# A change to a kernel

A Trainium2 kernel in Tile. Each change is traced through the code before it is run; then its result is given, and at the end why.

## The inputs

From the reference program:

~~~python
D_MODEL = 1024
BATCH = 1
SEQ = 1024
DEPTH = 1
N_HEADS_A = 4
HEAD_DIM_A = 64
W_A = N_HEADS_A * 2 * HEAD_DIM_A
N_HEADS_B = 4
HEAD_DIM_B = D_MODEL // 8
W_B = N_HEADS_B * HEAD_DIM_B
CONV_W = 4
Q_BLOCK = 128
MLSTM_CHUNK = 64
EPS = 1e-6
N_IN = 4 * W_A + 5 * W_B + 2 * N_HEADS_B + 2 * D_MODEL
kernel_name = "hybrid_diffattn_mlstm_gated_merge"
_drawn_inputs = setup_inputs
def setup_inputs(seed: int = 0) -> dict:
    key = jax.random.key(seed)
    ks = jax.random.split(key, 14)
    nrm = jax.random.normal
    x = nrm(ks[0], (BATCH, SEQ, D_MODEL), jnp.float32)
    norm_pre = 1.0 + 0.05 * nrm(ks[1], (DEPTH, D_MODEL), jnp.float32)
    norm_post = 1.0 + 0.05 * nrm(ks[2], (DEPTH, D_MODEL), jnp.float32)
    w_in = nrm(ks[3], (DEPTH, D_MODEL, N_IN), jnp.float32) * D_MODEL ** -0.5
    b_i = 0.1 * nrm(ks[4], (DEPTH, N_HEADS_B), jnp.float32)
    b_f = jnp.linspace(3.0, 6.0, N_HEADS_B, dtype=jnp.float32)[None, :] + 0.01 * nrm(ks[5], (DEPTH, N_HEADS_B), jnp.float32)
    b_if = jnp.concatenate([b_i, b_f], axis=-1)
    conv_qk = nrm(ks[6], (DEPTH, CONV_W, 2 * W_B), jnp.float32) * CONV_W ** -0.5
    lambda_qk = 0.1 * nrm(ks[7], (DEPTH, 4, HEAD_DIM_A), jnp.float32)
    norm_a = 1.0 + 0.05 * nrm(ks[8], (DEPTH, W_A), jnp.float32)
    norm_b = 1.0 + 0.05 * nrm(ks[9], (DEPTH, W_B), jnp.float32)
    w_a = nrm(ks[10], (DEPTH, W_A, D_MODEL), jnp.float32) * W_A ** -0.5
    w_b = nrm(ks[11], (DEPTH, W_B, D_MODEL), jnp.float32) * W_B ** -0.5
    w_out = nrm(ks[12], (DEPTH, D_MODEL, D_MODEL), jnp.float32) * D_MODEL ** -0.5
    return {"x": x, "norm_pre": norm_pre, "norm_post": norm_post, "w_in": w_in,
            "b_if": b_if, "conv_qk": conv_qk, "lambda_qk": lambda_qk,
            "norm_a": norm_a, "norm_b": norm_b, "w_a": w_a, "w_b": w_b, "w_out": w_out}
def setup_inputs(seed=0):
    import zlib
    import numpy as np
    out = dict(_drawn_inputs(seed))
    spreads = {}
    factors = {}
    for name, (base, spread) in spreads.items():
        noise = np.random.default_rng([zlib.crc32(name.encode()), seed]).standard_normal(out[name].shape)
        drawn = base * np.exp(spread * noise) if base else spread * noise
        out[name] = __import__('jax').numpy.asarray(drawn.astype(out[name].dtype))
    for name, factor in factors.items():
        out[name] = (out[name] * factor).astype(out[name].dtype)
    return out
~~~

## The kernel

This version passes the check below.

~~~python
import math
from contextlib import ExitStack
import concourse.bass as bass
import concourse.tile as tile
from concourse import mybir
from concourse._compat import with_exitstack
from concourse.masks import make_identity
F32 = mybir.dt.float32
F32R = mybir.dt.float32r
AF = mybir.ActivationFunctionType
ALU = mybir.AluOpType
PSUM = bass.MemoryType.PSUM
DRAM = bass.MemoryType.DRAM
P = 128
S = 1024
D = 1024
KT = D // P
NT = S // P
EPS = 1e-6
LAM_INIT = 0.8 - 0.6 * math.exp(-0.3 * 0)
NEG = -1.0e30
QA, KA, VA, ZA = 0, 512, 1024, 1536
QB, KB, VB, OB, ZB = 2048, 2560, 3072, 3584, 4096
GATES, GA, GB = 4608, 4616, 5640
NG = 8
CW = 264
WARM = 15
FB = 3
FW = (1.0, 0.6, 1.3, 1.0)
GB_AT = ((), (0, 1), (2, 3), (4, 5, 6, 7))
SUPPLY = (41.0, 51.0, 51.0, 51.0)
@with_exitstack
def kernel_body(
    ctx: ExitStack,
    tc: tile.TileContext,
    x: bass.AP,
    norm_pre: bass.AP,
    norm_post: bass.AP,
    w_in: bass.AP,
    b_if: bass.AP,
    conv_qk: bass.AP,
    lambda_qk: bass.AP,
    norm_a: bass.AP,
    norm_b: bass.AP,
    w_a: bass.AP,
    w_b: bass.AP,
    w_out: bass.AP,
    out: bass.AP,
):
    nc = tc.nc
    cp = ctx.enter_context(tc.tile_pool(name="cp", bufs=1))
    hp = ctx.enter_context(tc.tile_pool(name="hp", bufs=1))
    wp = ctx.enter_context(tc.tile_pool(name="wp", bufs=3))
    pp = ctx.enter_context(tc.tile_pool(name="pp", bufs=4))
    tp = ctx.enter_context(tc.tile_pool(name="tp", bufs=1))
    sp = ctx.enter_context(tc.tile_pool(name="sp", bufs=2))
    dp = ctx.enter_context(tc.tile_pool(name="dp", bufs=1, space=DRAM))
    ps_acc = ctx.enter_context(tc.tile_pool(name="ps_acc", bufs=3, space=PSUM))
    ps_s = ctx.enter_context(tc.tile_pool(name="ps_s", bufs=1, space=PSUM))
    ps_m = ctx.enter_context(tc.tile_pool(name="ps_m", bufs=3, space=PSUM))
    w_in_v = w_in[0].rearrange("(k p) n -> p k n", p=P)
    w_a_v = w_a[0].rearrange("(k p) n -> p k n", p=P)
    w_b_v = w_b[0].rearrange("(k p) n -> p k n", p=P)
    w_out_v = w_out[0].rearrange("(k p) n -> p k n", p=P)
    ordered = [False]
    def pin(ins):
        if ordered[0]:
            tc.keep_in_program_order(ins)
    def mm(*args, **kw):
        pin(nc.tensor.matmul(*args, **kw))
    def tr(**kw):
        pin(nc.tensor.transpose(**kw))
    def acc(name):
        return ps_acc.tile([P, 512], F32, tag="acc", name=name)
    def misc(name):
        return ps_m.tile([P, 512], F32, tag="m", name=name)
    def drain(gen):
        for _ in gen:
            pass
    def load_raw(name, shape, parts):
        raw = wp.tile(shape, F32, tag="raw", name=f"raw_{name}", bufs=2)
        for dst, src in parts:
            nc.sync.dma_start(dst(raw), src)
        return raw
    def split_raw(name, shape, raw, pool=None, tags=("wh", "wl"), bufs=3):
        pool = wp if pool is None else pool
        hi = pool.tile(shape, F32R, tag=tags[0], name=f"wh_{name}", bufs=bufs)
        lo = pool.tile(shape, F32R, tag=tags[1], name=f"wl_{name}", bufs=bufs)
        nc.scalar.copy(hi, raw)
        nc.vector.tensor_sub(lo, raw, hi.bitcast(F32))
        return hi, lo
    def load_split(name, shape, parts, **kw):
        return split_raw(name, shape, load_raw(name, shape, parts), **kw)
    def load_cols(name, view, c0, nk=KT):
        return load_split(
            name, [P, nk, P], [(lambda r: r, view[:, :, c0 : c0 + P])]
        )
    ident = cp.tile([P, P], F32, name="ident")
    make_identity(nc, ident)
    hh = hp.tile([P, KT, S], F32R, tag="hh", name="hh")
    hl = hp.tile([P, KT, S], F32R, tag="hl", name="hl")
    x_tags = ("I", "I", "J", "H")
    x_tiles = []
    def load_x(tt):
        xt = tp.tile([P, D], F32, tag=x_tags[tt % 4], name=f"x_{tt}",
                     bufs=2 if x_tags[tt % 4] == "I" else 1)
        for n0 in range(0, D, 512 if tt == 0 else D):
            n1 = n0 + (512 if tt == 0 else D)
            nc.sync.dma_start(xt[:, n0:n1], x[0, tt * P : (tt + 1) * P, n0:n1])
        x_tiles.append(xt)
    def half_parts(chunk, half):
        ks = slice(half * 4, half * 4 + 4)
        if chunk == 0:
            return CW, [
                (lambda r: r[:, :, 0:NG], w_in_v[:, ks, GATES : GATES + NG]),
                (lambda r: r[:, :, NG:CW], w_in_v[:, ks, VB : VB + 256]),
            ]
        c0 = {1: VB + 256, 2: OB, 3: OB + 256, 4: VA, 5: VA + 256}[chunk]
        return 256, [(lambda r: r, w_in_v[:, ks, c0 : c0 + 256])]
    def load_chunk(chunk, **kw):
        raws = []
        for half in range(2):
            n, parts = half_parts(chunk, half)
            raws.append(load_raw(f"c{chunk}_{half}", [P, 4, n], parts))
        def split():
            return n, [
                split_raw(f"c{chunk}_{half}", [P, 4, n], raws[half], **kw) for half in range(2)
            ]
        return split
    ones = cp.tile([P, P], F32, name="ones")
    nc.vector.memset(ones, 1.0)
    load_x(0)
    wst = cp.tile([P, 1], F32, name="wst")
    nc.scalar.activation(wst, ones[:, 0:1], AF.Square)
    pw = ps_s.tile([P, S], F32, tag="S", name="warm")
    for _ in range(WARM):
        nc.tensor.matmul(pw[:, 0:P], ones, ones, start=True, stop=True)
    npre = tp.tile([P, D], F32, tag="N", name="npre")
    nc.sync.dma_start(npre, norm_pre[0].partition_broadcast(P))
    chunk0 = load_chunk(0)
    load_x(1)
    chunk1 = load_chunk(1, pool=tp, tags=("A", "B"), bufs=2)
    scr = tp.tile([P, S], F32, tag="L", name="scr")
    lqk, lj, rows = scr[:, 0:256], scr[:, 256:320], scr[0:40, 320:448]
    uT, muT, gwT = scr[0:32, 448:576], scr[0:32, 576:832], scr[0:64, 832:960]
    nc.sync.dma_start(rows[0:32, :], conv_qk[0].rearrange("t (b p) -> (t b) p", p=P))
    nc.sync.dma_start(rows[32:36, :], norm_a[0].rearrange("(b p) -> b p", p=P))
    nc.sync.dma_start(rows[36:40, :], norm_b[0].rearrange("(b p) -> b p", p=P))
    bif = cp.tile([P, NG], F32, name="bif")
    nc.sync.dma_start(bif, b_if[0].partition_broadcast(P))
    nc.sync.dma_start(
        lqk, lambda_qk[0].rearrange("a b -> (a b)").partition_broadcast(P)
    )
    mhalf = cp.tile([P, 8], F32, name="mhalf")
    nc.gpsimd.memset(mhalf, -0.5)
    tri = cp.tile([P, P], F32, name="tri")
    nc.gpsimd.affine_select(
        out=tri, in_=ones, pattern=[[1, P]], compare_op=ALU.is_ge, fill=0.0,
        base=0, channel_multiplier=-1,
    )
    mask = cp.tile([P, P], F32, name="mask")
    nc.gpsimd.memset(mask, 0.0)
    nc.gpsimd.affine_select(
        out=mask, in_=mask, pattern=[[1, P]], compare_op=ALU.is_ge, fill=NEG,
        base=0, channel_multiplier=-1,
    )
    def norm_tile(tt):
        xt = x_tiles[tt]
        junk = tp.tile([P, D], F32, tag="K", name=f"xj_{tt}")
        st = sp.tile([P, 3], F32, tag="xst", name=f"xst_{tt}")
        parts = ((0, 512), (512, D)) if tt == 0 else ((0, D),)
        nc.scalar.activation(
            junk[:, : parts[0][1]], xt[:, : parts[0][1]], AF.Square, accum_out=st[:, 0:1]
        )
        if tt == 0:
            nc.vector.tensor_tensor_reduce(
                out=junk[:, 512:], in0=xt[:, 512:], in1=xt[:, 512:], scale=1.0, scalar=0.0,
                op0=ALU.mult, op1=ALU.add, accum_out=st[:, 1:2],
            )
            nc.vector.tensor_add(st[:, 0:1], st[:, 0:1], st[:, 1:2])
        nc.vector.tensor_scalar(st[:, 1:2], st[:, 0:1], 1.0 / D, EPS, ALU.mult, ALU.add)
        nc.gpsimd.tensor_tensor(st[:, 2:3], st[:, 1:2], mhalf[:, 0:1], ALU.pow)
        for n0, n1 in parts:
            nc.vector.scalar_tensor_tensor(
                out=xt[:, n0:n1], in0=xt[:, n0:n1], scalar=st[:, 2:3], in1=npre[:, n0:n1],
                op0=ALU.mult, op1=ALU.mult,
            )
        for half in range(2):
            pt = misc(f"xT_{tt}_{half}")
            for j in range(4):
                tr(
                    out=pt[:, j * P : (j + 1) * P],
                    in_=xt[:, (half * 4 + j) * P : (half * 4 + j + 1) * P],
                    identity=ident,
                )
            dst = (slice(None), slice(half * 4, half * 4 + 4), slice(tt * P, (tt + 1) * P))
            src = pt.rearrange("p (k t) -> p k t", k=4)
            nc.scalar.copy(hh[dst], src)
            nc.vector.tensor_sub(hl[dst], src, hh[dst].bitcast(F32))
    def tok_mm(chunk, tt):
        n, halves = chunk
        ps = acc("tok")
        ts_ = slice(tt * P, (tt + 1) * P)
        seq = [(half, k, i) for half in range(2) for k in range(4) for i in range(3)]
        if tt == 0:
            seq.sort(key=lambda e: (e[0], e[2], e[1]))
        for n_, (half, k, i) in enumerate(seq):
            a, b = ((hh, 0), (hl, 0), (hh, 1))[i]
            mm(
                ps[:, :n], a[:, half * 4 + k, ts_], halves[half][b][:, k, :],
                start=(n_ == 0), stop=(n_ == len(seq) - 1),
            )
            if n_ % 8 == 7:
                yield 0.85
        return ps
    gt = cp.tile([P, NG, NT], F32, name="gt")
    def big(name, shape, dtype=F32):
        return pp.tile(shape, dtype, tag="p", name=name)
    vb = [big(f"vb_{i}", [P, NT, 2, P + 1]) for i in range(2)]
    so = [big(f"so_{i}", [P, NT, 2, P + 1]) for i in range(2)]
    for i in range(2):
        nc.gpsimd.memset(vb[i][:, :, :, P : P + 1], 1.0)
        nc.gpsimd.memset(so[i][:, :, :, P : P + 1], 0.0)
    def tok_pass(ch, chunk, tt):
        ps = yield from tok_mm(chunk, tt)
        src = ps[:, 0:256].rearrange("p (h e) -> p h e", h=2)
        if ch == 0:
            nc.vector.tensor_add(gt[:, :, tt], ps[:, 0:NG], bif)
            nc.vector.tensor_copy(
                vb[0][:, tt, :, 0:P], ps[:, NG:CW].rearrange("p (h e) -> p h e", h=2)
            )
        elif ch == 1:
            nc.scalar.copy(vb[1][:, tt, :, 0:P], src)
        elif ch < 4:
            nc.scalar.activation(so[ch - 2][:, tt, :, 0:P], src, AF.Tanh, scale=0.5)
        else:
            nc.scalar.copy(va[ch - 4][:, tt], src)
    norm_tile(0)
    chunk0 = chunk0()
    for tt in range(NT):
        if tt + 2 < NT:
            load_x(tt + 2)
        if tt + 1 < NT:
            norm_tile(tt + 1)
        if tt == 0:
            chunk1 = chunk1()
        drain(tok_pass(0, chunk0, tt))
        drain(tok_pass(1, chunk1, tt))
    cols = cp.tile([P, 40], F32, name="cols")
    pc = misc("rowsT")
    tr(out=pc[:, 0:40], in_=rows, identity=ident[0:40, 0:40])
    nc.vector.tensor_scalar(cols[:, 0:32], pc[:, 0:32], 0.5, None, ALU.mult)
    nc.vector.tensor_scalar(cols[:, 32:36], pc[:, 32:36], 0.5 * (1.0 - LAM_INIT), None, ALU.mult)
    nc.vector.tensor_scalar(cols[:, 36:40], pc[:, 36:40], 0.5, None, ALU.mult)
    lam_s = cp.tile([P, 4], F32, name="lam_s")
    neglam = cp.tile([P, 1], F32, name="neglam")
    for i in range(2):
        nc.vector.tensor_tensor_reduce(
            out=lj, in0=lqk[:, i * 128 : i * 128 + 64], in1=lqk[:, i * 128 + 64 : i * 128 + 128],
            scale=1.0, scalar=0.0, op0=ALU.mult, op1=ALU.add, accum_out=lam_s[:, i : i + 1],
        )
    nc.scalar.activation(lam_s[:, 2:4], lam_s[:, 0:2], AF.Exp)
    nc.vector.tensor_sub(neglam, lam_s[:, 3:4], lam_s[:, 2:3])
    nc.vector.tensor_scalar(neglam, neglam, -LAM_INIT, None, ALU.add)
    ig = gt[:, 0:4, :].rearrange("p h c -> p (h c)")
    fg = gt[:, 4:8, :].rearrange("p h c -> p (h c)")
    def g32(name, n=32):
        return cp.tile([P, n], F32, name=name)
    ga_abs, ga_y, ga_w, ga_c, lf = (g32(f"gs{i}") for i in range(5))
    nc.vector.scalar_tensor_tensor(out=ga_abs, in0=fg, scalar=-1.0, in1=fg, op0=ALU.mult, op1=ALU.max)
    nc.scalar.activation(ga_y, ga_abs, AF.Exp, scale=-1.0)
    nc.vector.tensor_scalar(ga_w, ga_y, 1.0, None, ALU.add)
    nc.scalar.activation(lf, ga_w, AF.Ln)
    nc.vector.tensor_scalar(ga_c, ga_w, -1.0, None, ALU.add)
    nc.vector.tensor_sub(ga_c, ga_y, ga_c)
    nc.vector.tensor_add(lf, lf, ga_c)
    nc.vector.scalar_tensor_tensor(out=lf, in0=fg, scalar=0.0, in1=lf, op0=ALU.min, op1=ALU.subtract)
    pb = misc("gcum")
    mm(pb[:, 0:32], tri, lf, start=True, stop=True)
    mm(pb[:, 32:64], ones, lf, start=True, stop=True)
    bb = g32("bb", 64)
    nc.vector.tensor_copy(bb, pb[:, 0:64])
    b_c, bL = bb[:, 0:32], bb[:, 32:64]
    u_c = g32("u_c")
    nc.vector.tensor_sub(u_c, ig, b_c)
    pu = misc("uT")
    tr(out=pu[0:32, 0:P], in_=u_c, identity=ident)
    nc.vector.tensor_copy(uT, pu[0:32, 0:P])
    nc.vector.tensor_tensor_scan(
        out=muT[:, 0:P], data0=uT, data1=uT, initial=-3.0e38, op0=ALU.max, op1=ALU.max
    )
    nc.vector.tensor_copy(muT[:, P : 2 * P], muT[:, P - 1 : P].to_broadcast([32, P]))
    pm = misc("mu")
    tr(out=pm[:, 0:32], in_=muT[:, 0:P], identity=ident[0:32, 0:32])
    mm(pm[:, 32:64], muT[:, P : 2 * P], ident[0:32, 0:32], start=True, stop=True)
    mend, mprev, bLmu = g32("mend"), g32("mprev"), g32("bLmu")
    nc.vector.tensor_add(bLmu, bL, pm[:, 32:64])
    for h in range(4):
        hs = slice(h * 8, h * 8 + 8)
        nc.vector.tensor_tensor_scan(
            out=mend[:, hs], data0=bL[:, hs], data1=bLmu[:, hs], initial=0.0,
            op0=ALU.add, op1=ALU.max,
        )
    mend_v = mend.rearrange("p (h c) -> p h c", h=4)
    mprev_v = mprev.rearrange("p (h c) -> p h c", h=4)
    nc.vector.memset(mprev_v[:, :, 0:1], 0.0)
    nc.vector.tensor_copy(mprev_v[:, :, 1:8], mend_v[:, :, 0:7])
    gw = g32("gw", 64)
    gexp = g32("gexp", 96)
    g_c, wi_c = gw[:, 0:32], gw[:, 32:64]
    em_c, wk_c, dec_c = gexp[:, 0:32], gexp[:, 32:64], gexp[:, 64:96]
    nc.vector.tensor_tensor(g_c, mprev, pm[:, 0:32], ALU.max)
    nc.vector.tensor_sub(wi_c, mprev, g_c)
    nc.scalar.activation(wi_c, wi_c, AF.Exp)
    nc.vector.scalar_tensor_tensor(out=em_c, in0=b_c, scalar=-1.0, in1=g_c, op0=ALU.mult, op1=ALU.subtract)
    nc.vector.tensor_sub(dec_c, bL, mend)
    nc.vector.tensor_add(wk_c, u_c, dec_c)
    nc.vector.tensor_add(dec_c, dec_c, mprev)
    nc.scalar.activation(gexp, gexp, AF.Exp)
    nc.vector.tensor_scalar(wk_c, wk_c, P ** -0.5, None, ALU.mult)
    pg = misc("gwT")
    tr(out=pg[0:64, 0:P], in_=gw, identity=ident)
    nc.vector.tensor_copy(gwT, pg[0:64, 0:P])
    gw_d = dp.tile([64, P], F32, name="gw_d")
    nc.sync.dma_start(gw_d, gwT)
    def proj_half(wt, half):
        wh, wl = wt
        ps = acc("proj")
        ts_ = slice(half * 512, half * 512 + 512)
        for k in range(KT):
            for j, (a, b) in enumerate(((wh, hh), (wh, hl), (wl, hh))):
                mm(
                    ps, a[:, k, :], b[:, k, ts_],
                    start=(k == 0 and j == 0), stop=(k == KT - 1 and j == 2),
                )
            if k % 2:
                yield 1.28
        return ps
    y_d = dp.tile([8, P, S], F32, name="y_d")
    def proj_raw(name, col, tag, pad):
        wt = load_cols(name, w_in_v, col)
        dst = tp.tile([P, S + 4], F32, tag=tag, name=f"r_{name}", bufs=2)
        if pad:
            nc.gpsimd.memset(dst[:, 0:3], 0.0)
        o = 3 if pad else 0
        for half in range(2):
            ps = yield from proj_half(wt, half)
            nc.scalar.copy(dst[:, o + half * 512 : o + half * 512 + 512], ps)
        return dst
    def qk_proj(name, qc, kc, pad, res):
        res.append((yield from proj_raw(f"q{name}", qc, "A", pad)))
        res.append((yield from proj_raw(f"k{name}", kc, "B", pad)))
    def qk_proj_b(h, res):
        return qk_proj(f"b{h}", QB + h * P, KB + h * P, True, res)
    def qk_proj_a(h, res):
        return qk_proj(f"a{h}", QA + h * P, KA + h * P, False, res)
    def gate_z(col, head, slot):
        raw, rr, ncol, yt = head
        wt = load_cols(f"z{col}", w_in_v, col)
        ths = []
        for half in range(2):
            ps = yield from proj_half(wt, half)
            th = sp.tile([P, 512], F32, tag="zt", name="zt")
            nc.scalar.activation(th, ps, AF.Tanh, scale=0.5)
            nc.vector.scalar_tensor_tensor(
                out=th, in0=th, scalar=1.0, in1=ps, op0=ALU.add, op1=ALU.mult
            )
            ths.append(th)
            if half == 1:
                continue
            for hf in range(2):
                pt = misc("yT")
                for j in range(4):
                    tr(
                        out=pt[:, j * P : (j + 1) * P], in_=raw[:, hf * 4 + j], identity=ident
                    )
                nc.scalar.activation(
                    yt[:, hf * 512 : hf * 512 + 512], pt, AF.Copy, scale=ncol
                )
        for half in range(2):
            hs = slice(half * 512, half * 512 + 512)
            nc.gpsimd.tensor_mul(yt[:, hs], yt[:, hs], ths[half])
        nc.sync.dma_start(y_d[slot], yt)
    def mlstm_head(h, pads):
        qk = []
        for i, pad in enumerate(pads):
            blk = h + 4 * i
            cv = tp.tile([P, S], F32, tag="CD"[i], name=f"cv{i}_{h}")
            nc.vector.tensor_scalar(cv, pad[:, 0:S], cols[:, blk : blk + 1], None, ALU.mult)
            for t in range(1, 4):
                nc.vector.scalar_tensor_tensor(
                    out=cv, in0=pad[:, t : t + S], scalar=cols[:, t * 8 + blk : t * 8 + blk + 1],
                    in1=cv, op0=ALU.mult, op1=ALU.add,
                )
            th = tp.tile([P, S], F32, tag="E", name=f"th{i}_{h}")
            nc.scalar.activation(th, cv, AF.Tanh)
            nc.vector.scalar_tensor_tensor(
                out=cv, in0=th, scalar=1.0, in1=cv, op0=ALU.add, op1=ALU.mult
            )
            qk.append(cv)
        qc, kc = qk
        dt_ = tp.tile([P, NT, P], F32, tag="F", name=f"dt_{h}")
        nc.sync.dma_start(
            dt_.rearrange("p c t -> p (c t)"),
            gw_d[h * 8 : h * 8 + 8, :].rearrange("a b -> (a b)").partition_broadcast(P),
        )
        qi = tp.tile([P, S], F32, tag="G", name=f"qi_{h}")
        nc.sync.dma_start(
            qi, gw_d[32 + h * 8 : 40 + h * 8, :].rearrange("a b -> (a b)").partition_broadcast(P)
        )
        nc.vector.tensor_sub(dt_, mask.unsqueeze(1).to_broadcast([P, NT, P]), dt_)
        nc.gpsimd.tensor_mul(qi, qi, qc)
        raw = tp.tile([P, NT, P + 1], F32, tag="H", name=f"raw_{h}")
        stb = sp.tile([P, 4, NT], F32, tag="stb", name=f"stb_{h}")
        cn = None
        v_h, so_h = vb[h // 2], so[h // 2]
        for c in range(NT):
            hc = h * 8 + c
            cs = slice(c * P, (c + 1) * P)
            nc.scalar.activation(dt_[:, c], dt_[:, c], AF.Exp, bias=u_c[:, hc : hc + 1])
            pst = misc("sT")
            mm(pst[:, 0:P], kc[:, cs], qc[:, cs], start=True, stop=True)
            sm = sp.tile([P, P], F32, tag="sm", name="sm")
            nc.vector.scalar_tensor_tensor(
                out=sm, in0=pst[:, 0:P], scalar=P ** -0.5, in1=dt_[:, c], op0=ALU.mult, op1=ALU.mult
            )
            pn = misc("num")
            mm(pn[:, 0 : P + 1], sm, v_h[:, c, h % 2, :], start=True, stop=(c == 0))
            if c > 0:
                mm(pn[:, 0 : P + 1], qi[:, cs], cn, start=False, stop=True)
            nc.vector.scalar_tensor_tensor(
                out=raw[:, c], in0=so_h[:, c, h % 2, :], scalar=1.0, in1=pn[:, 0 : P + 1],
                op0=ALU.add, op1=ALU.mult,
            )
            junk = sp.tile([P, P], F32, tag="junk", name="junk")
            nc.scalar.activation(junk, raw[:, c, 0:P], AF.Square, accum_out=stb[:, 1, c : c + 1])
            if c < NT - 1:
                pk = misc("kT")
                tr(out=pk[:, 0:P], in_=kc[:, cs], identity=ident)
                kw = sp.tile([P, P], F32, tag="kw", name="kw")
                nc.scalar.activation(kw, pk[:, 0:P], AF.Copy, scale=wk_c[:, hc : hc + 1])
                pu_ = misc("upd")
                mm(pu_[:, 0 : P + 1], kw, v_h[:, c, h % 2, :], start=True, stop=True)
                cn_new = sp.tile([P, P + 1], F32, tag="cn", name="cn")
                if c == 0:
                    nc.vector.tensor_copy(cn_new, pu_[:, 0 : P + 1])
                else:
                    nc.vector.scalar_tensor_tensor(
                        out=cn_new, in0=cn, scalar=dec_c[:, hc : hc + 1], in1=pu_[:, 0 : P + 1],
                        op0=ALU.mult, op1=ALU.add,
                    )
                cn = cn_new
        hs = slice(h * 8, h * 8 + 8)
        den = raw[:, :, P]
        ss, dd, rr = (stb[:, i, :] for i in range(1, 4))
        nc.vector.scalar_tensor_tensor(
            out=dd, in0=den, scalar=-1.0, in1=em_c[:, hs], op0=ALU.mult, op1=ALU.max
        )
        nc.vector.tensor_tensor(dd, dd, den, ALU.max)
        nc.vector.scalar_tensor_tensor(
            out=dd, in0=dd, scalar=4.0 * EPS, in1=dd, op0=ALU.mult, op1=ALU.mult
        )
        nc.vector.scalar_tensor_tensor(
            out=ss, in0=ss, scalar=1.0 / P, in1=dd, op0=ALU.mult, op1=ALU.add
        )
        nc.gpsimd.tensor_tensor(rr, ss, mhalf, ALU.pow)
        yt = tp.tile([P, S], F32, tag="N", name=f"yb_{h}")
        return finish_head(raw[:, :, 0:P], rr, cols[:, 36 + h : 37 + h], yt)
    def finish_head(raw, rr, ncol, yt):
        for hf in range(2):
            cs = slice(hf * 4, hf * 4 + 4)
            nc.vector.tensor_mul(
                raw[:, cs], raw[:, cs], rr[:, cs].unsqueeze(2).to_broadcast([P, 4, P])
            )
        return raw, rr, ncol, yt
    def build_gm():
        gm = tp.tile([P, S], F32, tag="L", name="gm")
        nc.gpsimd.iota(gm, pattern=[[-1, S]], base=S - P, channel_multiplier=1,
                       allow_small_or_imprecise_dtypes=True)
        nc.gpsimd.tensor_scalar(gm, gm, -2.0, 0.0, ALU.mult, ALU.add)
        nc.gpsimd.affine_select(
            out=gm, in_=gm, pattern=[[-1, S]], compare_op=ALU.is_ge, fill=-1.0e32,
            base=S - P, channel_multiplier=1,
        )
        return gm
    h0, h1 = slice(0, 64), slice(64, 128)
    def stacks(h, qk):
        qs = [tp.tile([P, S], F32R, tag="CD"[c], name=f"qs{c}_{h}") for c in range(2)]
        khh = [tp.tile([P, S], F32R, tag="EF"[c], name=f"khh{c}_{h}") for c in range(2)]
        kll = [tp.tile([P, S], F32R, tag="GH"[c], name=f"kll{c}_{h}") for c in range(2)]
        tmp = tp.tile([P, S], F32R, tag="J", name=f"qtmp_{h}")
        q, k = (t[:, 0:S] for t in qk)
        nc.scalar.copy(qs[0][h0, :], q[h0, :])
        nc.scalar.copy(tmp[h1, :], q[h1, :])
        nc.vector.tensor_sub(tmp[h0, :], q[h0, :], qs[0][h0, :].bitcast(F32))
        nc.vector.tensor_sub(qs[1][h1, :], q[h1, :], tmp[h1, :].bitcast(F32))
        nc.sync.dma_start(qs[0][h1, :].bitcast(F32), tmp[h0, :].bitcast(F32))
        nc.sync.dma_start(qs[1][h0, :].bitcast(F32), tmp[h1, :].bitcast(F32))
        for c, hr in ((0, h0), (1, h1)):
            nc.scalar.copy(khh[c][hr, :], k[hr, :])
            nc.vector.tensor_sub(kll[c][hr, :], k[hr, :], khh[c][hr, :].bitcast(F32))
        for kk in (khh, kll):
            nc.sync.dma_start(kk[0][h1, :].bitcast(F32), kk[0][h0, :].bitcast(F32))
            nc.sync.dma_start(kk[1][h0, :].bitcast(F32), kk[1][h1, :].bitcast(F32))
        return qs, khh, kll
    def attn_head(h, stk, gm, after, res):
        if h > 0:
            nc.gpsimd.tensor_scalar(gm, gm, 0.25, 0.0, ALU.mult, ALU.add)
        qs, khh, kll = stk
        raw = tp.tile([P, NT, P], F32, tag="N", name=f"oa_{h}")
        sth = sp.tile([P, 5, NT], F32, tag="sth", name=f"sth_{h}")
        live = {}
        def score(i, c):
            nk = (i + 1) * P
            if c == 0:
                live[i] = [sp.tile([P, 4], F32, tag="ast", name="ast")]
            st = live[i][0]
            pss = ps_s.tile([P, S], F32, tag="S", name="S")
            for n0 in range(0, nk, 512):
                n1 = min(nk, n0 + 512)
                lhs = qs[c][:, i * P : (i + 1) * P]
                mm(pss[:, n0:n1], lhs, khh[c][:, n0:n1], start=True, stop=False)
                mm(pss[:, n0:n1], lhs, kll[c][:, n0:n1], start=False, stop=True)
            pr = tp.tile([P, S], F32, tag="IJ"[c], name=f"p{c}", bufs=2 - c)
            nm = st[:, c : c + 1]
            nc.vector.tensor_tensor_reduce(
                out=pr[:, :nk], in0=pss[:, :nk], in1=gm[:, (7 - i) * P : S],
                scale=-0.125, scalar=3.0e38, op0=ALU.add, op1=ALU.min, accum_out=nm,
            )
            nc.scalar.activation(
                pr[:, :nk], pr[:, :nk], AF.Exp, bias=nm, scale=-1.0,
                accum_out=sth[:, c, i : i + 1],
            )
            live[i].append(pr)
        def combine(i):
            nk = (i + 1) * P
            st, p0, p1 = live[i]
            nc.vector.reciprocal(st[:, 2:3], sth[:, 1, i : i + 1])
            nc.vector.scalar_tensor_tensor(
                out=st[:, 3:4], in0=sth[:, 0, i : i + 1], scalar=st[:, 2:3], in1=neglam,
                op0=ALU.mult, op1=ALU.mult,
            )
            nc.vector.scalar_tensor_tensor(
                out=p0[:, :nk], in0=p1[:, :nk], scalar=st[:, 3:4], in1=p0[:, :nk],
                op0=ALU.mult, op1=ALU.add,
            )
        def turn(i):
            p0 = live[i][1]
            pT = tp.tile([P, NT, P], F32, tag="K", name="pT")
            live[i] = pT
            for j0 in range(0, i + 1, 4):
                j1 = min(i + 1, j0 + 4)
                pt = misc("pT")
                for j in range(j0, j1):
                    tr(
                        out=pt[:, (j - j0) * P : (j - j0 + 1) * P],
                        in_=p0[:, j * P : (j + 1) * P], identity=ident,
                    )
                nc.scalar.copy(
                    pT[:, j0:j1], pt[:, 0 : (j1 - j0) * P].rearrange("p (j t) -> p j t", t=P)
                )
        def weigh(i):
            pT = live.pop(i)
            pv = misc("pv")
            for j in range(i + 1):
                mm(
                    pv[:, 0:P], pT[:, j], va[h // 2][:, j, h % 2, :], start=(j == 0), stop=(j == i)
                )
            nc.scalar.activation(raw[:, i], pv[:, 0:P], AF.Square, accum_out=sth[:, 2, i : i + 1])
            nc.scalar.copy(raw[:, i], pv[:, 0:P])
        for i in range(NT + 1):
            w = i + FB
            if i < NT:
                score(i, 0)
                yield w * FW[0]
                score(i, 1)
                combine(i)
                if i == NT - 1:
                    after()
                yield w * FW[1]
            if i > 0:
                turn(i - 1)
                yield w * FW[2]
                weigh(i - 1)
                yield w * FW[3]
        l0, ss, dd, rr = sth[:, 0, :], sth[:, 2, :], sth[:, 3, :], sth[:, 4, :]
        nc.vector.scalar_tensor_tensor(out=dd, in0=l0, scalar=EPS, in1=l0, op0=ALU.mult, op1=ALU.mult)
        nc.vector.scalar_tensor_tensor(
            out=ss, in0=ss, scalar=1.0 / P, in1=dd, op0=ALU.mult, op1=ALU.add
        )
        nc.gpsimd.tensor_tensor(rr, ss, mhalf, ALU.pow)
        res.append(
            finish_head(raw, rr, cols[:, 32 + h : 33 + h], raw.rearrange("p c t -> p (c t)"))
        )
    def run_tok(ch):
        chunk = load_chunk(ch)()
        if ch >= 4:
            va.append(big(f"va_{ch}", [P, NT, 2, P]))
        for tt in range(NT):
            yield from tok_pass(ch, chunk, tt)
    mr = {}
    gates = {}
    def gate(name, gcol, d, tg):
        wt = load_cols(f"{name}g{d}", w_in_v, gcol + d * P)
        for half in range(2):
            ps = yield from proj_half(wt, half)
            nc.scalar.activation(tg[:, half * 512 : half * 512 + 512], ps, AF.Tanh, scale=0.5)
        gates[name, d] = tg
    def gate_b(d):
        if d < 4:
            if d % 2 == 0:
                mr[d // 2] = big(f"m_{d // 2}", [P, 2, S])
            tg = mr[d // 2][:, d % 2, :]
        else:
            tg = tp.tile([P, S], F32, tag="AABB"[d - 4], name=f"gb_{d}", bufs=2)
        yield from gate("b", GB, d, tg)
    fill = []
    def pull(due):
        while due > 0 and fill:
            try:
                due -= next(fill[0])
            except StopIteration:
                fill.pop(0)
        return due
    def weave(chain, supply):
        total = sum((i + FB) * f for i in range(NT + 1) for n, f in enumerate(FW)
                    if (i < NT if n < 2 else i > 0))
        due = 0.0
        for want in chain:
            due = pull(due + want * supply / total)
    va = []
    nxt = []
    drain(qk_proj_b(0, nxt))
    drain(run_tok(2))
    for h in range(4):
        yt = mlstm_head(h, nxt)
        nxt = []
        drain(qk_proj_b(h + 1, nxt) if h < 3 else qk_proj_a(0, nxt))
        drain(gate_z(ZB + h * P, yt, 4 + h))
        if h == 0:
            drain(run_tok(3))
        if h == 2:
            drain(run_tok(4))
    gm = build_gm()
    ordered[0] = True
    stk = stacks(0, nxt)
    for h in range(4):
        yt, nxt = [], []
        if h < 3:
            qk_gen = qk_proj_a(h + 1, nxt)
            fill.append(qk_gen)
        if h == 0:
            fill.append(run_tok(5))
        else:
            fill += [gate_b(d) for d in GB_AT[h]]
        def after():
            nonlocal stk
            while qk_gen in fill:
                pull(0.01)
            if h < 3:
                stk = stacks(h + 1, nxt)
        weave(attn_head(h, stk, gm, after, yt), SUPPLY[h])
        fill.insert(0, gate_z(ZA + h * P, yt[0], h))
    while fill:
        pull(1.0)
    ordered[0] = False
    for i in (2, 3):
        mr[i] = big(f"m_{i}", [P, 2, S])
    def split_y(name, slot, tags):
        res = []
        for h in range(4):
            src = wp.tile([P, S], F32, tag="raw", name=f"{name}_{h}", bufs=2)
            nc.sync.dma_start(src, y_d[slot + h])
            y_hi = tp.tile([P, S], F32R, tag=tags[h], name=f"{name}h_{h}", bufs=tbufs[tags[h]])
            y_lo = tp.tile([P, S], F32R, tag=tags[4 + h], name=f"{name}l_{h}", bufs=tbufs[tags[4 + h]])
            nc.scalar.copy(y_hi, src)
            nc.vector.tensor_sub(y_lo, src, y_hi.bitcast(F32))
            res.append((y_hi, y_lo))
        return res
    tbufs = {t: (2 if t in "ABI" else 1) for t in "ABCDEFGHIJKLMN"}
    def merge_pass(name, w_v, slot, tags, first):
        wts = {}
        def gate_a(d):
            if d < 8 and not first:
                drain(gate("a", GA, d, tp.tile([P, S], F32, tag="CD"[d % 2], name="gat")))
        def merge(d):
            if d % 2 == 0:
                wts[d // 2] = load_split(
                    f"{name}w{d}", [P, 4, 256],
                    [(lambda r: r, w_v[:, :, d * P : d * P + 256])],
                )
            wh, wl = wts[d // 2]
            tg = gates.pop((name, d))
            md = mr[d // 2][:, d % 2, :]
            dc = slice((d % 2) * P, (d % 2) * P + P)
            for half in range(2):
                hs = slice(half * 512, half * 512 + 512)
                ps = acc("mrg")
                for kt in range(4):
                    y_hi, y_lo = ys[kt]
                    for j, (a, b) in enumerate(((wh, y_hi), (wh, y_lo), (wl, y_hi))):
                        mm(
                            ps, a[:, kt, dc], b[:, hs],
                            start=(kt == 0 and j == 0), stop=(kt == 3 and j == 2),
                        )
                nc.vector.scalar_tensor_tensor(
                    out=(md if first else tg)[:, hs], in0=tg[:, hs], scalar=1.0, in1=ps,
                    op0=ALU.add, op1=ALU.mult,
                )
                if not first:
                    nc.vector.tensor_add(md[:, hs], md[:, hs], tg[:, hs])
        gate_a(0)
        ys = split_y(f"y{name}", slot, tags)
        for d in range(8):
            gate_a(d + 1)
            merge(d)
    merge_pass("b", w_b_v, 4, "CDEFGHNK", True)
    merge_pass("a", w_a_v, 0, "AABBIIJL", False)
    mh = hp.tile([P, KT, S], F32R, tag="hh", name="mh")
    ml = hp.tile([P, KT, S], F32R, tag="hl", name="ml")
    for d in range(8):
        src = mr[d // 2][:, d % 2, :]
        nc.scalar.copy(mh[:, d], src)
        nc.vector.tensor_sub(ml[:, d], src, mh[:, d].bitcast(F32))
    npost = tp.tile([P, D], F32, tag="K", name="npost")
    nc.sync.dma_start(npost, norm_post[0].partition_broadcast(P))
    orow = [big(f"o_{i}", [P, 2, D]) for i in range(4)]
    ssq = cp.tile([P, NT, 4], F32, name="ssq")
    for cc in range(4):
        c0 = cc * 256
        halves = [
            load_split(
                f"o{cc}_{k}", [P, 4, 256],
                [(lambda r: r, w_out_v[:, k * 4 : k * 4 + 4, c0 : c0 + 256])],
            )
            for k in range(2)
        ]
        for tt in range(NT):
            ts_ = slice(tt * P, (tt + 1) * P)
            ps = acc("out")
            for kt in range(KT):
                wh, wl = halves[kt // 4]
                for i, (a, b) in enumerate(((mh, wh), (mh, wl), (ml, wh))):
                    mm(
                        ps[:, 0:256], a[:, kt, ts_], b[:, kt % 4, :],
                        start=(kt == 0 and i == 0), stop=(kt == KT - 1 and i == 2),
                    )
            junk = sp.tile([P, 512], F32, tag="zt", name="oj")
            nc.scalar.activation(
                junk[:, 0:256], ps[:, 0:256], AF.Square, scale=D ** -0.5,
                accum_out=ssq[:, tt, cc : cc + 1],
            )
            orr = orow[tt // 2][:, tt % 2, :]
            nc.vector.tensor_mul(orr[:, c0 : c0 + 256], ps[:, 0:256], npost[:, c0 : c0 + 256])
            if cc == 0:
                nc.gpsimd.tensor_scalar(
                    ssq[:, tt, 0:1], ssq[:, tt, 0:1], 1.0, 4.0 * EPS, ALU.mult, ALU.add
                )
            else:
                nc.gpsimd.tensor_add(ssq[:, tt, 0:1], ssq[:, tt, 0:1], ssq[:, tt, cc : cc + 1])
            if cc == 3:
                st = sp.tile([P, 3], F32, tag="ost", name="ost")
                nc.gpsimd.tensor_tensor(st[:, 2:3], ssq[:, tt, 0:1], mhalf[:, 0:1], ALU.pow)
                xr = tp.tile([P, D], F32, tag="EF"[tt % 2], name="xr")
                nc.sync.dma_start(xr, x[0, ts_, :])
                for n0 in range(0, D, 512):
                    ns = slice(n0, n0 + 512)
                    nc.vector.scalar_tensor_tensor(
                        out=orr[:, ns], in0=orr[:, ns], scalar=st[:, 2:3], in1=xr[:, ns],
                        op0=ALU.mult, op1=ALU.add,
                    )
                    nc.sync.dma_start(out[0, ts_, ns], orr[:, ns])
_INS = ["x", "norm_pre", "norm_post", "w_in", "b_if", "conv_qk", "lambda_qk",
        "norm_a", "norm_b", "w_a", "w_b", "w_out"]
_OUTS = [((1, S, D), "float32")]
def kernel(**inputs):
    import numpy as _np
    import concourse.bacc as _bacc
    import concourse.tile as _tile
    from concourse import mybir as _mybir
    from concourse.bass_utils import run_bass_kernel_spmd as _run
    nc = _bacc.Bacc("TRN2", target_bir_lowering=False, num_devices=1)
    arrays, args = {}, []
    for name in _INS:
        a = _np.ascontiguousarray(inputs[name])
        arrays[f"in_{name}_dram"] = a
        args.append(nc.dram_tensor(f"in_{name}_dram", a.shape, _mybir.dt.from_np(a.dtype), kind="ExternalInput").ap())
    for i, (shape, dtype) in enumerate(_OUTS):
        dt = _mybir.dt.from_np(_np.dtype(dtype))
        args.append(nc.dram_tensor(f"out_{i}_dram", shape, dt, kind="ExternalOutput").ap())
    with _tile.TileContext(nc) as tc:
        kernel_body(tc, *args)
    r = _run(nc, [arrays], core_ids=[0])
    return r.results[0]["out_0_dram"]
~~~

## The check

Each version is built for the chip and then run in the instruction-level simulator with its race detector on. The run must end, and the outputs must be finite and agree with the reference within bounds. A version can fail by a data race, a semaphore race, a deadlock, NaN or inf, wrong values, a read of memory that it has not written, or a refusal by the build. The simulator fills memory that was never written with NaN and refuses most reads of bytes that still belong to an earlier tile. Tile gives a tile its slot at its first write; tiles of one tag take their slots in the order in which the code first writes them, while other ready work may be reordered; a deadlock over slots is found when the kernel is built.

## Change 1, to the kernel above

~~~diff
--- before.py
+++ after.py
@@ -25,7 +25,8 @@
 NG = 8
 CW = 264
 WARM = 15
-FB = 3
+FB = 5
+LAST = 14
 FW = (1.0, 0.6, 1.3, 1.0)
 GB_AT = ((), (0, 1), (2, 3), (4, 5, 6, 7))
 SUPPLY = (41.0, 51.0, 51.0, 51.0)
@@ -569,7 +570,7 @@
             nc.scalar.activation(raw[:, i], pv[:, 0:P], AF.Square, accum_out=sth[:, 2, i : i + 1])
             nc.scalar.copy(raw[:, i], pv[:, 0:P])
         for i in range(NT + 1):
-            w = i + FB
+            w = share(i)
             if i < NT:
                 score(i, 0)
                 yield w * FW[0]
@@ -615,6 +616,8 @@
             tg = tp.tile([P, S], F32, tag="AABB"[d - 4], name=f"gb_{d}", bufs=2)
         yield from gate("b", GB, d, tg)
     fill = []
+    def share(i):
+        return i + FB if i < NT else LAST
     def pull(due):
         while due > 0 and fill:
             try:
@@ -623,11 +626,24 @@
                 fill.pop(0)
         return due
     def weave(chain, supply):
-        total = sum((i + FB) * f for i in range(NT + 1) for n, f in enumerate(FW)
+        total = sum(share(i) * f for i in range(NT + 1) for n, f in enumerate(FW)
                     if (i < NT if n < 2 else i > 0))
         due = 0.0
         for want in chain:
             due = pull(due + want * supply / total)
+    tbufs = {t: (2 if t in "ABI" else 1) for t in "ABCDEFGHIJKLMN"}
+    def split_y(name, slot, tags):
+        res = []
+        for h in range(4):
+            src = wp.tile([P, S], F32, tag="raw", name=f"{name}_{h}", bufs=2)
+            nc.sync.dma_start(src, y_d[slot + h])
+            y_hi = tp.tile([P, S], F32R, tag=tags[h], name=f"{name}h_{h}", bufs=tbufs[tags[h]])
+            y_lo = tp.tile([P, S], F32R, tag=tags[4 + h], name=f"{name}l_{h}", bufs=tbufs[tags[4 + h]])
+            nc.scalar.copy(y_hi, src)
+            nc.vector.tensor_sub(y_lo, src, y_hi.bitcast(F32))
+            res.append((y_hi, y_lo))
+        return res
+    ys_b = []
     va = []
     nxt = []
     drain(qk_proj_b(0, nxt))
@@ -636,7 +652,11 @@
         yt = mlstm_head(h, nxt)
         nxt = []
         drain(qk_proj_b(h + 1, nxt) if h < 3 else qk_proj_a(0, nxt))
-        drain(gate_z(ZB + h * P, yt, 4 + h))
+        gz = gate_z(ZB + h * P, yt, 4 + h)
+        if h == 3:
+            fill.append(gz)
+        else:
+            drain(gz)
         if h == 0:
             drain(run_tok(3))
         if h == 2:
@@ -659,6 +679,8 @@
                 pull(0.01)
             if h < 3:
                 stk = stacks(h + 1, nxt)
+            else:
+                ys_b.extend(split_y("yb", 4, "CDEFGHLK"))
         weave(attn_head(h, stk, gm, after, yt), SUPPLY[h])
         fill.insert(0, gate_z(ZA + h * P, yt[0], h))
     while fill:
@@ -666,19 +688,7 @@
     ordered[0] = False
     for i in (2, 3):
         mr[i] = big(f"m_{i}", [P, 2, S])
-    def split_y(name, slot, tags):
-        res = []
-        for h in range(4):
-            src = wp.tile([P, S], F32, tag="raw", name=f"{name}_{h}", bufs=2)
-            nc.sync.dma_start(src, y_d[slot + h])
-            y_hi = tp.tile([P, S], F32R, tag=tags[h], name=f"{name}h_{h}", bufs=tbufs[tags[h]])
-            y_lo = tp.tile([P, S], F32R, tag=tags[4 + h], name=f"{name}l_{h}", bufs=tbufs[tags[4 + h]])
-            nc.scalar.copy(y_hi, src)
-            nc.vector.tensor_sub(y_lo, src, y_hi.bitcast(F32))
-            res.append((y_hi, y_lo))
-        return res
-    tbufs = {t: (2 if t in "ABI" else 1) for t in "ABCDEFGHIJKLMN"}
-    def merge_pass(name, w_v, slot, tags, first):
+    def merge_pass(name, w_v, ys, first):
         wts = {}
         def gate_a(d):
             if d < 8 and not first:
@@ -710,12 +720,11 @@
                 if not first:
                     nc.vector.tensor_add(md[:, hs], md[:, hs], tg[:, hs])
         gate_a(0)
-        ys = split_y(f"y{name}", slot, tags)
         for d in range(8):
             gate_a(d + 1)
             merge(d)
-    merge_pass("b", w_b_v, 4, "CDEFGHNK", True)
-    merge_pass("a", w_a_v, 0, "AABBIIJL", False)
+    merge_pass("b", w_b_v, ys_b, True)
+    merge_pass("a", w_a_v, split_y("ya", 0, "AABBIIJN"), False)
     mh = hp.tile([P, KT, S], F32R, tag="hh", name="mh")
     ml = hp.tile([P, KT, S], F32R, tag="hl", name="ml")
     for d in range(8):
~~~

### Trace

1. Hunks in diff order.
 - Constants: `FB` goes 3 to 5, and `LAST = 14` is new.
 - `attn_head`: `w = share(i)`. Only the yield values change.
 - `share` is new, `weave` uses it for `total`, and `tbufs`/`split_y` move up. `ys_b = []` is new.
 - mLSTM loop: for `h == 3`, `gz` (`gate_z(ZB + 384, yt, 7)`) is appended to `fill` instead of being drained. Among others it touches tags H (`raw_3`), N (`yb_3`), zt, raw, wh/wl, the PSUM tags acc and m, and `y_d[7]`.
 - `after()`: at head 3 it calls `split_y("yb", 4, "CDEFGHLK")`, touching tags C to H, L, K and raw, and `y_d[4..7]`.
 - `merge_pass` takes `ys`. The "a" split uses "AABBIIJN" where J and L ended the list before.

2. Names. `share` and `weave` are bound before the weave calls run. `attn_head` is a generator, so its body looks up `share` only when iterated. `tbufs` is bound above the main loop. `qk_gen` at h=3 is the finished generator of h=2, so `while qk_gen in fill` ends at once. No name is missing.

3. Numbers of the weave. The first two factors give sum(i+5, i=0..7) = 68, times 1.6 = 108.8. The last two give sum(i+5, i=1..7) + 14 = 63 + 14 = 77, times 2.3 = 177.1. `total` = 285.9. With SUPPLY[0] = 41, one unit of want buys 0.1434 of fill.

4. `fill` when head 0 starts is [gz, qk_gen, run_tok(5)], because gz is appended inside the earlier loop. gz has emitted nothing yet, since a generator body starts at its first `next`. At that point `ordered[0]` is already True, so every `mm` and `tr` in gz goes through `tc.keep_in_program_order`.

5. Question: who still holds tag H when `stacks(0, nxt)` writes it? `mlstm_head(3)` wrote `raw = tp.tile([P, NT, P + 1], F32, tag="H", ...)`, and `tp` has bufs=1 for H. The readers still to come are gz's `tr(out=pt..., in_=raw[:, hf * 4 + j], identity=ident)`. A tile's release depends on all its accessors, so `raw_3` keeps H until those eight transposes have run.
 `stacks` allocates `kll[1]` with "GH"[1] = H and first writes it in `nc.vector.tensor_sub(kll[c][hr, :], ...)` for c=1. That write must wait for gz's transposes.

6. Where do those transposes stand in the PE order? By hand:
 - `score(0, 0)`: matmuls on qs[0], khh[0] (E) and kll[0] (G). They do not need H. It yields 5 × 1.0, so due = 0.717.
 - `pull(0.717)`: gz's first `next` loads the weights and emits the six matmuls of k=0,1, then yields 1.28. due = −0.563 and pull returns.
 - `score(0, 1)`: `mm(pss[:, n0:n1], lhs, kll[c][:, n0:n1], ...)` with c=1 reads kll[1], tag H. It is pinned.
 - gz's transposes need the whole of `proj_half(wt, 0)`, that is four yields of 1.28, followed by one more `next`. They therefore stand behind `score(0, 1)` in the kept order.

7. Closing that chain: the `score(0,1)` matmul waits for kll[1]'s data. kll[1]'s first write waits for slot H. H waits for gz's transposes of `raw_3`. Those transposes are kept behind the `score(0,1)` matmul. That is a cycle with no way out: H has one slot, and all the PE instructions in it are pinned, since `ordered[0] = True` precedes `stacks`. In the version before the change, `drain(gate_z(...))` emitted the transposes ahead of `stacks`, so the release came first.

8. Question: does tag N suffer likewise? `yb_3` is first written by gz's `nc.scalar.activation(yt[...], pt, AF.Copy, ...)`, and `oa_0` by weigh(0)'s Square. Wants ahead of weigh(0): 5 + 3 + 6 + 3.6 + 7.8 = 25.4, worth 3.64. Three gz yields supply 3.84, so gz has not reached its transposes by then. `oa_0` takes N before `yb_3` and keeps it until `gate_z(ZA)` of head 0 is done, which is emitted after gz. gz's copies then wait behind a tile of head 0. A second obstacle on the same hunk, although step 7 already stops the program.

9. `after()` at h=3. It runs after `score(7,1)` and `combine(7)`.
 - Tags C to H: the last reads of the stacks are those score matmuls, already emitted. Tag L: gm's last read is score(7,1)'s reduce, also emitted. These close.
 - Tag K, bufs 1: `yl_3` of the "yb" split takes K here, but `turn(6)` and `turn(7)` still follow, each with `pT = tp.tile([P, NT, P], F32, tag="K", name="pT")`. `yl_3` is released only by the last merge matmuls of pass b, so pT of turn(6) waits for those.
 - Can the merge run ahead? Its matmuls are unpinned, but each `ps = acc("mrg")` comes behind the acc tiles of `gate_z(ZA + 3*P)`. That gate is inserted only after the weave ends, so its pinned matmuls follow turn(6)'s transposes. Its acc tiles are first written in code order, ahead of the merge's. The merge waits for PE work behind turn(6), and turn(6)'s copies into pT wait for the merge. PE goes on only until `weigh(6)`'s matmul, which needs pT. A second independent cycle.

10. DRAM order: `split_y` reads `y_d[7]`, written by gz's `nc.sync.dma_start(y_d[slot], yt)`. gz heads `fill` and is long emitted by head 3, so Tile tracks write before read. This place closes.

11. The "a" split with N in place of L: `oa_3` in N is read and written by `gate_z(ZA + 3*P)`, drained by `while fill` before the split, so the release can happen. No fault there.

12. Weighing. The changed values are all written before being read, and no new operand breaks an engine rule: the instructions are the old ones, moved. Three slot conflicts remain. The first met is tag H between `raw_3` and `kll[1]` under pinned PE order, which does not depend on the schedule. Tag K at head 3 is another of the same kind. The forecast is a deadlock over slots, found while the kernel is built.

Verdict before the run: it deadlocks (chance of passing: 3 in 100).

### Result

The version deadlocked.

~~~text
DeadlockException: Deadlock detected!
Tile wh_c5_0_3469 (needed by I-3471, InstTensorCopy from kernel.py::90) is waiting for a slot of tag 'wh' of pool 'wp' (bufs=3); all of that tag's slots are held by wh_ka1_3351, wh_qa1_3216, wh_z4480_3064.
Tile kll1_0_3037 (needed by I-3048, InstTensorTensor from kernel.py::502) is waiting for a slot of tag 'H' of pool 'tp' (bufs=1); all of that tag's slots are held by raw_3_2755.
Tile raw_z1536_3684 (needed by I-3685, InstDMACopy from kernel.py::84) is waiting for a slot of tag 'raw' of pool 'wp' (bufs=2); all of that tag's slots are held by raw_c5_0_3465, raw_c5_1_3467.
If the tiles on a line above must be live at the same time, raise bufs= for their tag or give some of them another tag.
  line 800, in kernel: with _tile.TileContext(nc) as tc:
~~~

## Trying a fix

Steps 5 to 7 found it: kll1_0_3037 waits for tag H, held by raw_3_2755; the wh and raw lines stand behind it. Steps 8 and 9 name tags N and K. A repair can use slots outside all three rings; tag p has two for head 3, J serves yl_3.

~~~diff
--- before.py
+++ after.py
@@ -412,5 +412,8 @@
         nc.vector.tensor_sub(dt_, mask.unsqueeze(1).to_broadcast([P, NT, P]), dt_)
         nc.gpsimd.tensor_mul(qi, qi, qc)
-        raw = tp.tile([P, NT, P + 1], F32, tag="H", name=f"raw_{h}")
+        if h == 3:
+            raw = big(f"raw_{h}", [P, NT, P + 1])
+        else:
+            raw = tp.tile([P, NT, P + 1], F32, tag="H", name=f"raw_{h}")
         stb = sp.tile([P, 4, NT], F32, tag="stb", name=f"stb_{h}")
         cn = None
@@ -466,5 +469,8 @@
         )
         nc.gpsimd.tensor_tensor(rr, ss, mhalf, ALU.pow)
-        yt = tp.tile([P, S], F32, tag="N", name=f"yb_{h}")
+        if h == 3:
+            yt = big(f"yb_{h}", [P, S])
+        else:
+            yt = tp.tile([P, S], F32, tag="N", name=f"yb_{h}")
         return finish_head(raw[:, :, 0:P], rr, cols[:, 36 + h : 37 + h], yt)
     def finish_head(raw, rr, ncol, yt):
@@ -681,5 +687,5 @@
                 stk = stacks(h + 1, nxt)
             else:
-                ys_b.extend(split_y("yb", 4, "CDEFGHLK"))
+                ys_b.extend(split_y("yb", 4, "CDEFGHLJ"))
         weave(attn_head(h, stk, gm, after, yt), SUPPLY[h])
         fill.insert(0, gate_z(ZA + h * P, yt[0], h))
~~~

Tag p has four slots: va_4 and raw_3 take those of vb_0 and so_0, yb_3 and va_5 those of vb_1 and so_1. The gate frees raw_3 and yb_3 before m_0 and m_1 come. Tag J is last read by combine(7), ahead of after(). No ring grows, so space is unchanged. The risk left is another wait, as head 0 leaves part of run_tok(5) to head 1, where c5 and z1536 fill all three wh slots. Chance of passing: 85 in 100.

The patched version passed the check.

The run confirms the patch as a whole; it was not run on a chip. It cures the fault: `raw_3` and `yb_3` no longer hold or ask for the slots of tags H and N, and `yl_3` takes a slot whose last reader is already emitted, with the deferred gate and early `split_y` kept. The `N` and `J` hunks were not tested alone, so neither is proven needed. The price is in `"AABBIIJN"`: its J tile now waits for pass b. K, free after `weigh(7)`, could serve there.

## Why change 1 failed

Tile releases a slot only after all accessors of its tile, and `keep_in_program_order` holds the matrix instructions in emission order. A last read by a matrix instruction that is so held behind a matmul waiting for that slot's next tile therefore never comes. Before the change, `drain(gate_z(...))` emitted the transposes before `stacks` and before `ordered[0] = True`.

On a chip. The build stops while the instructions are being ordered, so no program exists and nothing reaches a chip.

The trace in hindsight. The forecast was right. Steps 5 to 7 decided it, and the message confirms the pair of step 5. The recount gives 285.9, 0.717 and 3.64, as written.

The result does not settle steps 8 and 9, since no run tested either alone. The code supports both. In step 8 the ring closes through `zt`: its two slots stay with `gz` until `yb_3` gets N, while the head 0 gate that frees `oa_0` needs `zt`. In the patched version `yb_3` is a tile of tag p and does not ask for N. The K fault of step 9 is gone too: `yl_3` takes J, whose last reader, `combine(7)`, is emitted before `split_y` in `after()`.

To carry over. When a drained generator becomes interleaved filler under a pinned engine order, list each tile it still reads or writes. Where a later tile must take that tile's slot, check that the last uses are emitted before the pinned instruction that needs the later tile.
